# A change to a kernel

A Trainium2 kernel in raw Bass. Each change is traced through the code before it is run; then its result is given, and at the end why.

## The inputs

From the reference program:

~~~python
D_MODEL = 1024
BATCH = 1
SEQ = 256
DEPTH = 2
MOBA_HEADS = 8
HEAD_DIM = 64
MOBA_BLOCK = 256
MOBA_TOPK = 3
MOBA_Q_CHUNK = 16
MLA_HEADS = 8
MLA_Q_LORA = 384
MLA_KV_LORA = 256
MLA_NOPE = 64
MLA_ROPE = 32
MLA_V = 64
ROPE_THETA = 10000.0
DIFF_HEADS = 4
DIFF_QK = 64
DIFF_V = 2 * DIFF_QK
PLE_DIM = 256
Q_BLOCK = 128
NORM_EPS = 1e-5
NEG = -1e30
MOBA_W = MOBA_HEADS * HEAD_DIM
MLA_W = MLA_HEADS * MLA_V
DIFF_W = DIFF_HEADS * DIFF_V
DIFF_QK_W = DIFF_HEADS * 2 * DIFF_QK
IN_SIZES = (MOBA_W, MOBA_W, MOBA_W, MOBA_W,
            MLA_Q_LORA, MLA_KV_LORA, MLA_ROPE, MLA_W,
            DIFF_QK_W, DIFF_QK_W, DIFF_W, DIFF_W)
IN_WIDTH = sum(IN_SIZES)
N_BRANCH = 3
ALPHA = (2 * DEPTH) ** 0.25
BETA = (8 * DEPTH) ** -0.25
D_MIX = D_MODEL
GROUP_DIM = 64
W_A = D_MIX // 4
W_SSD = D_MIX // 2
W_CONF = D_MIX - W_A - W_SSD
A_CONV = 3
SSD_HEAD_DIM = 64
SSD_HEADS = W_SSD // SSD_HEAD_DIM
SSD_GROUPS = 2
SSD_STATE = 128
SSD_CONV = 4
SSD_CHUNK = 128
CONF_KERNEL = 31
def setup_inputs(seed=0):
    out = dict(first_inputs(seed))
    for name, value in second_inputs(seed + 1).items():
        if name != "x":
            out[name + "_2"] = value
    return out
def setup_inputs(seed=0):
    import zlib
    import numpy as np
    out = dict(_drawn_inputs(seed))
    spreads = {}
    factors = {'mla_q_norm_g': 8.0,
     'mla_kv_norm_g': 8.0,
     'diff_lambda': 2.862,
     'diff_subln_g': 8.0,
     'b_merge': 8.0,
     'conf_ln_g_2': 4.339,
     'conf_ln_b_2': 5.741,
     'norm_final_2': 8.107,
     'conv_ssd_b_2': 3.349,
     'ssd_norm_w_2': 3.432,
     'norm_ffn_2': 2.703}
    for name, (base, spread) in spreads.items():
        noise = np.random.default_rng([zlib.crc32(name.encode()), seed]).standard_normal(out[name].shape)
        drawn = base * np.exp(spread * noise) if base else spread * noise
        out[name] = __import__('jax').numpy.asarray(drawn.astype(out[name].dtype))
    for name, factor in factors.items():
        out[name] = (out[name] * factor).astype(out[name].dtype)
    return out
~~~

## The kernel

This version passes the check below. Parts that the changes do not touch are left out, as marked.

~~~python
from contextlib import ExitStack
import numpy as np
import concourse.bass as bass
from concourse import mybir
F32 = mybir.dt.float32
ACT = mybir.ActivationFunctionType
ALU = mybir.AluOpType
AX = mybir.AxisListType
P = 128
S = 256
TT = S // P
D = 1024
DT = D // P
# ... lines 14 to 26 left out
RING = 3
# ... lines 28 to 30 left out
SLOT = 2048
# ... lines 32 to 35 left out
LOG_EXP = "natural_log_exp_and_others"
# ... lines 37 to 41 left out
C_IDENT, C_DIST, C_MASK, C_TRI, C_MASKT, C_ROT, C_COS, C_SIN, C_LAM, C_DESC, C_IOTA, C_END = (
# ... lines 43 to 64 left out
    half = ROPE // 2
# ... lines 66 to 108 left out
        before = [i for i in range(g) if self.bank[i] == self.bank[g]]
# ... lines 110 to 113 left out
ORDER1 = [
    ("pt", "a"), ("pl0", "a"), ("pl1", "a"), ("pl2", "a"), ("pl3", "a"),
# ... lines 116 to 147 left out
assert N_UNITS1 % RING == 0
# ... lines 149 to 154 left out
KINDS1 = [["split" if name in SPLIT_WEIGHTS and cols in (256, 512) else "plain" for name, _, cols, _ in units]
# ... lines 156 to 165 left out
def half_of(unit, t, n=P):
    return unit.rearrange("p (k t n) -> p t k n", t=2, n=n)[:, t]
# ... lines 168 to 171 left out
def build_kernel(nc, a, out):
    ctx = ExitStack()
    with ctx:
# ... lines 175 to 178 left out
        def sem(name):
            return ctx.enter_context(nc.semaphore(name))
        def signal(name, per=0):
            return Signal(sem(name), per)
        bank = [ctx.enter_context(nc.psum_tensor(f"bank{i}", [P, 512], F32)) for i in range(8)]
        m0 = ExitStack()
        ring = sb("ring", [P, RING, SLOT], m0)
        whi = sb_r("weights_high", [P, 2, SLOT], m0)
        wlo = sb_r("weights_low", [P, 2, SLOT], m0)
        m0.close()
        ring_e = sb("ring_experts", [P, RING + 4, SLOT])
# ... lines 190 to 198 left out
        ident = cst[:, C_IDENT:C_IDENT + P]
# ... lines 200 to 241 left out
        peT = sc[:, :, :].rearrange("p m c -> p (m c)")[:, 0:2 * S].rearrange("p (k s) -> p k s", s=S)
# ... lines 243 to 310 left out
        xgh, xgl = (xgh0, xgh1), (xgl0, xgl1)
        wlast = rs2[:, :, :].rearrange("p a s -> p (a s)")
        lsum = over[:, 3, :]
        ewh = sb_r("expert_weights_high", [P, SPLITS_E, SLOT], m2)
        ewl = sb_r("expert_weights_low", [P, SPLITS_E, SLOT], m2)
        m2.close()
        landed = [signal(f"w_landed{i}", 16 * N_UNITS1 // RING) for i in range(RING)]
        landed_e = [signal(f"expert_w_landed{i}") for i in range(RING_E)]
        w_free = signal("w_slot_free", PLAIN1)
        eh_done, el_done, e_used = (signal(n, UNITS_E) for n in (
            "expert_w_high_done", "expert_w_low_done", "expert_unit_used"))
        hi_done, lo_done = (signal(n, 2 * len(SPLIT1)) for n in ("w_high_done", "w_low_done"))
        used = signal("split_half_used", len(SPLIT1))
        xh_ready, xl_ready = signal("x_high_ready", 4), signal("x_low_ready", 4)
        wo3_in, router_in = signal("last_out_weights_landed", 16), sem("router_weights_landed")
        h_part, hh_ready, hl_ready = (signal(n, 4) for n in ("h_tiles_ready", "h_high_ready", "h_low_ready"))
        first_units = N_UNITS1 * LAYERS
        def split_unit(layer, q):
            if q < len(SPLIT1):
                return layer * N_UNITS1 + SPLIT_AT[layer][q]
            if layer + 1 < LAYERS:
                return (layer + 1) * N_UNITS1 + SPLIT_AT[layer + 1][q - len(SPLIT1)]
            return first_units + split_at2[q - len(SPLIT1)]
        def unit_wait(eng, n):
            eng.wait_ge(landed[n % RING].h, 16 * (n // RING + 1))
        ident_in, cst_in, x_in = sem("identity_landed"), sem("constants_landed"), sem("x_landed")
        ones_set = sem("ones_set")
        x0_full = sem("x_transposed")
        x_ready = signal("x_ready", DT)
        par_in = signal("params_landed", 16)
        full = signal("group_full", sum(n not in STEPS for n, _ in ORDER1))
        dr_a = signal("drained_by_scalar", sum(o == "a" for _, o in ORDER1))
        dr_v = signal("drained_by_vector", sum(o == "v" for _, o in ORDER1))
        r2_ready = signal("r_gated", 4)
        G1 = Groups([x for x in ORDER1 if x[0] not in STEPS], full, {"a": dr_a, "v": dr_v, "r": r2_ready}, own=OWN1)
        nb = len(BATCHES)
        sc_full, sc_max, p_exp, p_ready, p_turned, pT_ready, pv_full, y_ready = (
            signal(n, nb) for n in ("scores_full", "scores_max", "probs_exp", "probs_ready",
                                    "probs_turned", "probsT_ready", "pv_full", "y_ready"))
        z_tanh = signal("z_tanh", 6)
        ms_std, ms_done = (signal(n, 1) for n in ("latent_std", "latent_normed"))
        dn_sq, dn_std = (signal(n, 1) for n in ("diff_squares", "diff_std"))
        gated = signal("branch_gated", 3)
        dt_neg, dt_w = signal("dt_neg_abs", 1), signal("dt_exp_plus_1", 1)
        lamp, lame = signal("lambda_sums", 1), signal("lambda_exp", 1)
        halfb = signal("half_bias", 1)
        rope_q, kroped, kall = signal("q_roped", 4), signal("k_roped", 1), signal("k_rope_spread", 1)
        mgd = signal("merged", 8)
        y_high, y_split = signal("branch_high", 3), signal("branch_low", 3)
        mh_ready, ml_ready = signal("merged_high_ready", 4), signal("merged_low_ready", 4)
        rh_ready, rl_ready = signal("r_high_ready", 4), signal("r_low_ready", 4)
# ... lines 362 to 367 left out
        def unit_view(slot, cols, k):
            return ring[:, slot, 0:k * cols].rearrange("p (k n) -> p k n", n=cols)
        def slot_e(u):
            return (u + RING) % RING_E
        def expert_unit(u, cols, k):
            return ring_e[:, slot_e(u), 0:k * cols].rearrange("p (k n) -> p k n", n=cols)
        def views(b, n=2):
            return bank[b][:, :].rearrange("p (t s) -> p t s", t=n)
# ... lines 376 to 389 left out
        assert (first_units + len(units2)) % RING == 0 and FFE % 512 == 0
        kinds2 = ["split" if name in ("w_in_2", "ffn_w_gate_2", "ffn_w_up_2", "ffn_w_down_2") and cols != 8 else "plain"
                  for name, _, _, cols, _ in units2]
# ... lines 393 to 400 left out
        wo3 = ring_e[:, RING + 3, :].rearrange("p (k n) -> p k n", n=256)
# ... lines 402 to 406 left out
        def slot_freed(n):
            if n < RING:
                return w_free.h, n + 1
            v = n - RING
            if kinds[v] == "plain":
                return w_free.h, RING + kinds[:v + 1].count("plain")
            return lo_done.h, 2 * kinds[:v + 1].count("split")
        OVER = TOP * S // (P + 1)
        def source(name, layer, c0, cols, k):
            if name in ("ffn_w_down_2",):
                return a[name][layer, c0:c0 + k * P, :].rearrange("(k p) n -> p k n", p=P)
            return a[name][layer, 0:k * P, c0:c0 + cols].rearrange("(k p) n -> p k n", p=P)
        block = ctx.enter_context(nc.Block())
        out_full, out_done = signal("out_rows_ready"), sem("out_written")
        full2 = signal("group2_full", len(ORDER2))
        d2a = signal("drained2_by_scalar", sum(o == "a" for _, o in ORDER2))
        d2v = signal("drained2_by_vector", sum(o == "v" for _, o in ORDER2))
        G2 = Groups(ORDER2, full2, {"a": d2a, "v": d2v}, BANKS2)
        rt_full = signal("router_full")
        over_ready = signal("over_list_ready")
        def unit_used(eng, turn, m, s=0):
            eng.wait_ge(e_used.h, turn * UNITS_E + s * 6 + (m + 1))
# ... lines 429 to 436 stand in the diff
                    src = {"p": "p", "w_a": "w_branch_a", "w_b": "w_branch_b", "w_c": "w_branch_c",
                           "w_pg": "w_ple_gate", "w_uq": "mla_w_uq", "w_ukv": "mla_w_ukv"}.get(name, name)
# ... lines 439 to 444 stand in the diff
                sp.wait_ge(*slot_freed(first_units + u))
                sp.dma_start(unit_view(u % RING, unit[3], unit[4]), source(*unit)).then_inc(
                    landed[u % RING].h, 16)
                if unit[0] == "w_out_2" and unit[2] == 512:
                    sp.wait_ge(full2.h, full2.at(unit[1], G2.index("z1") + 1))
                    sp.dma_start(wo3, source("w_out_2", unit[1], 768, 256, 8)).then_inc(wo3_in.h, 16)
            sp.dma_start(wr_flat, source("moe_router_2", 0, 0, 8, 8)).then_inc(router_in, 16)
            def load(turn, e, m, name, half, step, s=0):
                rows = a[name][0]
                if name == "moe_w_down_2":
                    dram = rows[bass.ds(e, 1), bass.ds(step * 512 + half * S, S), :]
                    view = expert_unit(m, 1024, 2)
                else:
                    dram = rows[bass.ds(e, 1), half * 512:half * 512 + 512, bass.ds(step * 512, 512)]
                    view = expert_unit(m, 512, 4)
                if not (isinstance(turn, int) and turn * UNITS_E + m < RING_E):
                    sp.wait_ge(el_done.h, turn * UNITS_E + s * 6 + (m - RING_E + 1))
                sp.dma_start(view, dram.rearrange("o (k p) n -> p (o k) n", p=P)).then_inc(
                    landed_e[slot_e(m)].h, 16)
            def expert(turn, e, ahead=None, done=0):
                with sp.Fori(0, HS - 1 - done) as s:
                    for j, (name, half) in enumerate(STEP_E):
# ... lines 467 to 475 left out
            sp.wait_ge(full2.h, full2.at(1, G2.index("ab") + 1))
            for m in range(3):
                load(0, 0, m, *FIRST_E[m], 0)
            sp.wait_ge(full2.h, full2.at(1, G2.index("wo0") + 1))
            load(0, 0, 3, *FIRST_E[3], 0)
            sp.wait_ge(full2.h, full2.at(1, G2.index("wo1") + 1))
            load(0, 0, 4, "moe_w_gate_2", 0, 1)
            sp.wait_ge(full2.h, full2.at(1, G2.index("wo2") + 1))
# ... lines 484 to 487 left out
            with sp.Fori(1, EXPERTS - 1) as e:
                expert(e, e, e + 1)
            expert(EXPERTS - 1, EXPERTS - 1)
            sp.wait_ge(over_ready.h, 1)
            n_over = sp.value_load(over_n[0:1, 0:1], min_val=0, max_val=OVER)
            with sp.Fori(0, OVER) as k:
                with sp.If(n_over > k):
                    e = sp.value_load(over_n[0:1, bass.ds(k + 1, 1)], min_val=0, max_val=EXPERTS - 1)
# ... lines 496 to 498 left out
            for n in range(4):
                sp.wait_ge(out_full.h, n + 1)
                sp.dma_start(out[0, n // 2 * P:(n // 2 + 1) * P, n % 2 * 512:n % 2 * 512 + 512],
                             h[:, 2 * n:2 * n + 2, :].rearrange("p a s -> p (a s)")).then_inc(out_done, 16)
            sp.wait_ge(out_done, 16 * 4)
# ... lines 504 to 516 left out
        pad0, eps_set = sem("pads_cleared"), sem("eps_set")
# ... lines 518 to 539 left out
        def _(pe):
# ... lines 541 to 547 left out
            def split_project(b, slot, lo_at, x, count):
                wh, wl = (w[:, slot, :].rearrange("p (k n) -> p k n", n=S) for w in (whi, wlo))
                for t in range(2):
                    pe.wait_ge(lo_done.h, lo_at + t)
                    cols = slice(t * P, (t + 1) * P)
                    for kk in range(DT):
                        mm(views(b)[:, t, :], wh[:, kk, cols], x[0][:, kk, :], kk == 0, False)
                        mm(views(b)[:, t, :], wh[:, kk, cols], x[1][:, kk, :], False, False)
                        ins = mm(views(b)[:, t, :], wl[:, kk, cols], x[0][:, kk, :], False, kk == DT - 1)
                    ins.then_inc((used if t == 0 else count).h, 1)
            def split_project_first(b, slot, lo_at, x, count, wait_high, wait_low):
                wh, wl = (w[:, slot, :].rearrange("p (k n) -> p k n", n=S) for w in (whi, wlo))
                pe.wait_ge(lo_done.h, lo_at + 1)
                for kk in range(DT):
                    if kk % 2 == 0:
                        wait_high(kk // 2)
                    for t in range(2):
                        cols = slice(t * P, (t + 1) * P)
                        mm(views(b)[:, t, :], wh[:, kk, cols], x[0][:, kk, :], kk == 0 and t == 0, False, share=True)
                        mm(views(b)[:, t, :], wl[:, kk, cols], x[0][:, kk, :], False, False, share=True)
# ... lines 568 to 575 left out
            def split_half(b, half, slot, lo_at, x, count):
                wh, wl = (w[:, slot, :].rearrange("p (k n) -> p k n", n=512) for w in (whi, wlo))
                pe.wait_ge(lo_done.h, lo_at + half)
                for t in range(2):
                    cols = slice(half * S + t * P, half * S + (t + 1) * P)
                    for kk in range(4):
                        mm(views(b)[:, t, :], wh[:, kk, cols], x[0][:, kk, :], kk == 0, False)
                        mm(views(b)[:, t, :], wh[:, kk, cols], x[1][:, kk, :], False, False)
                        ins = mm(views(b)[:, t, :], wl[:, kk, cols], x[0][:, kk, :], False, kk == 3)
                    if t == 1:
                        ins.then_inc(count.h, 1)
                    elif half == 0:
                        ins.then_inc(used.h, 1)
            def split_values(b, slot, lo_at, x, count):
                wh, wl = (w[:, slot, :].rearrange("p (k n) -> p k n", n=S) for w in (whi, wlo))
                pe.wait_ge(lo_done.h, lo_at + 1)
                for t in range(TT):
                    rows = slice(t * P, (t + 1) * P)
                    for kk in range(DT):
                        mm(views(b)[:, t, :], x[0][:, kk, rows], wh[:, kk, :], kk == 0, False)
                        mm(views(b)[:, t, :], x[1][:, kk, rows], wh[:, kk, :], False, False)
                        ins = mm(views(b)[:, t, :], x[0][:, kk, rows], wl[:, kk, :], False, kk == DT - 1)
                    ins.then_inc((used if t == 0 else count).h, 1)
            def keep_busy(b, count):
# ... lines 600 to 615 stand in the diff
                    at = unit[0]
                    unit[0] += 1
                    u, before = TAKEN1[layer][at], TAKEN1[layer][at - 1]
                    assert KINDS1[layer][u] == kind
                    owed[0] = w_free if at and KINDS1[layer][before] == "plain" else None
                    return u
                def take(cols, k):
                    u = turn_to("plain")
                    s = landed[u % RING]
                    pe.wait_ge(s.h, s.at(layer, 16 * (u // RING + 1)))
                    return unit_view(u % RING, cols, k)
                def take_split(name, x=(xh, xl)):
                    turn_to("split")
                    q = splits[0]
                    splits[0] += 1
                    assert SPLIT1[q] == name
                    return q % 2, lo_done.at(layer, 2 * q + 1), x, full
                def begin(name):
                    g = G1.index(name)
                    if g < BANKS and layer:
                        G1.wait_drained(pe, layer - 1, [n for n, b in zip(G1.names, G1.bank) if b == g][-1])
                    return G1.wait_bank(pe, layer, name)
# ... lines 638 to 646 left out
                def scores(n):
# ... lines 648 to 660 left out
                    def qk(m):
# ... lines 662 to 664 left out
                        part = slice(HD * (m % 2), HD * (m % 2) + HD)
# ... lines 666 to 676 left out
                def turn(n):
                    pe.wait_ge(p_ready.h, p_ready.at(layer, n + 1))
                    maps = 2 if BATCHES[n][0] == "diff" else 4
                    for b, c0 in ((4, 256), (5, 0), (6, 128)):
                        for m in range(maps):
                            ins = pe.transpose(bank[b][:, m * P:(m + 1) * P], sc[:, m, c0:c0 + P], ident)
# ... lines 683 to 705 left out
                for name, who in ORDER1:
# ... lines 707 to 714 left out
                    elif name == "mc2":
                        w = take(160, 8)
                        b = begin(name)
                        for kk in range(8):
                            mm(views(b)[:, 0, :], w[:, kk, 0:P], xT[:, kk, :], kk == 0, kk == 7)
                        for kk in range(8):
                            ins = mm(views(b)[HD:MLA_D, 1, :], w[:, kk, P:P + ROPE], xT[:, kk, :],
                                     kk == 0, kk == 7)
                        ins.then_inc(full.h, 1)
                    elif name == "ms":
                        G1.wait_drained(pe, layer, "mc2")
                        b = begin(name)
                        for kk in range(3):
                            mm(views(b)[:, 0, :], ONES[Q_LORA], gates[:, kk, :], kk == 0, kk == 2)
                        for kk in range(2):
                            ins = mm(views(b)[:, 1, :], ONES[KV_LORA], gates[:, 3 + kk, :], kk == 0, kk == 1)
                        ins.then_inc(full.h, 1)
                    elif name == "pt":
                        w = take(256, 2)
                        b = begin(name)
                        for kk in range(2):
                            for t in range(TT):
# ... lines 737 to 742 stand in the diff
                            w = take(1024, 2)
                            G1.wait_drained(pe, layer, "pt")
                        project(name, w[:, :, 256 * j:256 * j + 256], peT, 2)
                    elif name[:2] == "uq":
                        if name == "uq0":
                            pe.wait_ge(ms_done.h, ms_done.at(layer, 1))
                        project(name, take(192, 3), cn, 3, m=MLA_D)
                    elif name[:1] == "r":
                        if name == "rk":
                            G1.wait_drained(pe, layer, "mc2")
                            src, width = kr[0:MLA_D, :], S
                        else:
                            j = int(name[2])
                            G1.wait_drained(pe, layer, f"uq{j}")
                            src, width = qb[0:MLA_D, 2 * j:2 * j + 2, :], 2 * S
                        b = begin(name)
                        mm(bank[b][0:MLA_D, 0:width], cst[0:MLA_D, C_ROT:C_ROT + MLA_D], src,
                           True, True).then_inc(full.h, 1)
                    elif name[:2] == "kn":
                        j = int(name[2])
                        if j == 0:
                            w = take(1024, 2)
# ... lines 765 to 810 left out
                    else:
                        if name == "aq0":
                            if layer == 0:
                                pe.wait_ge(cst_in, 16)
# ... lines 815 to 820 left out
            keep_busy(7, 10)
# ... lines 822 to 830 left out
            def take(cols, k):
                u = turn_to("plain")
                unit_wait(pe, first_units + u)
                return unit_view(u % RING, cols, k)
# ... lines 835 to 842 left out
            def mixer(m):
# ... lines 844 to 854 left out
                def out_first(j):
# ... lines 856 to 865 left out
                    outs[j] = unit_view(u % RING, 256, 8)
# ... lines 867 to 874 left out
                for name, _ in ORDER2:
                    if name == "ms":
# ... lines 877 to 879 left out
                        keep_busy(7, 8)
# ... lines 881 to 906 left out
                    elif name[:2] == "xt":
# ... lines 908 to 911 left out
                        for kk in range(4):
                            ins = pe.transpose(bank[b][:, kk * P:(kk + 1) * P], xc[:, kk, t * P:(t + 1) * P], ident)
# ... lines 914 to 971 left out
            def norm(n):
# ... lines 973 to 979 left out
                if n < 3:
                    keep_busy(7, 4 if n == 1 else 14)
                if n > 1:
                    pe.wait_ge(nrm["h"].h, n - 1)
            def down(slot, lo_at, h_at, x):
                wh, wl = (w[:, slot, :].rearrange("p (k n) -> p k n", n=D) for w in (whi, wlo))
                for half in range(2):
                    pe.wait_ge(lo_done.h, lo_at + half)
                    if half == 0:
                        pe.wait_ge(ff_h.h, h_at)
                    for t in range(half, DT, 2):
                        cols = slice(t * P, (t + 1) * P)
                        for kk in range(2):
                            mm(views(4 + t // 2)[:, half, :], wh[:, kk, cols], hfh[:, x, kk, :], False, False, share=True)
                            mm(views(4 + t // 2)[:, half, :], wh[:, kk, cols], hfl[:, x, kk, :], False, False, share=True)
                            ins = mm(views(4 + t // 2)[:, half, :], wl[:, kk, cols], hfh[:, x, kk, :], False, False,
# ... lines 996 to 1034 left out
            for t in range(TT):
                for half in range(2):
                    for kk in range(4):
                        ins = pe.transpose(bank[4 + 2 * t + half][:, kk * P:(kk + 1) * P],
                                           h[:, 4 * half + kk, t * P:(t + 1) * P], ident)
# ... lines 1040 to 1048 left out
            def gather(pair, part, buf, banks=(6, 7)):
                if part == 0:
                    pe.wait_ge(picked.h, picked.at(pair, 2))
                for n, b in enumerate(banks):
                    for kk in range(2):
                        k = 4 * part + 2 * n + kk
                        for t in range(TT):
                            cols = slice(k * P, (k + 1) * P)
                            mm(bank[b][:, kk * S:(kk + 1) * S], htokh[:, t, cols], pick[:, buf, t, :], t == 0, False)
                            ins = mm(bank[b][:, kk * S:(kk + 1) * S], htokl[:, t, cols], pick[:, buf, t, :], False,
                                     t == TT - 1)
                    ins.then_inc(xg_full.h, 1)
            def turn_places(turn, pair, buf, half):
                pe.wait_ge(picked.h, picked.at(pair, half + 1))
                pe.wait_ge(gates_in.h, gates_in.at(pair, half + 1))
                slots = slice(half * P, half * P + P)
                for t in range(TT):
                    pe.transpose(bank[5][:, t * P:(t + 1) * P], pick[:, buf, t, slots].bitcast(F32), ident)
# ... lines 1067 to 1078 left out
            def x_of(side):
                buf, half = side
                slots = slice(half * P, half * P + P)
# ... lines 1082 to 1095 left out
            def down_e(turn, m, half, s=0, first=False):
                wh, wl = (w[:, m % SPLITS_E, :].rearrange("p (k n) -> p k n", n=D) for w in (ewh, ewl))
                pe.wait_ge(eh_done.h, turn * UNITS_E + s * 6 + (m + 1))
                for kk in range(2):
                    for n in range(2):
                        cols = slice(n * 512, n * 512 + 512)
                        mm(bank[3 + n][:, :], hdTh[:, 2 * half + kk, :], wh[:, kk, cols], first and kk == 0, False,
                           share=True)
                        mm(bank[3 + n][:, :], hdTl[:, 2 * half + kk, :], wh[:, kk, cols], False, False, share=True)
# ... lines 1105 to 1110 left out
            def turn_hidden(turn, q):
                pe.wait_ge(mo_h.h, turn * HS + (q + 1))
                for c in range(4):
                    ins = pe.transpose(bank[2][:, c * P:(c + 1) * P], hd[:, c * P:(c + 1) * P], ident)
# ... lines 1115 to 1199 left out
            for half in range(2):
                pe.wait_ge(comb.h, comb.at(n_over + (EXPERTS - 1), 2 * half + 2))
                for t in range(TT):
                    for kk in range(4):
                        ins = pe.transpose(bank[1 + 2 * half + t][:, kk * P:(kk + 1) * P],
                                           xT[:, 4 * half + kk, t * P:(t + 1) * P], ident)
                    ins.then_inc(fin_full.h, 1)
        @block.scalar
        def _(act):
# ... lines 1209 to 1212 left out
            def split(slot, landed_at, q_slot, free, halves=(0, 1), width=P):
                act.wait_ge(landed[slot].h, landed_at)
                for t in halves:
                    if free:
                        free(t)
                    copy(half_of(whi[:, q_slot, :], t, width), half_of(ring[:, slot, :], t, width)).then_inc(
                        hi_done.h, 1)
            act.wait_ge(eps_set, 3)
            def split1(layer, q, halves=(0, 1)):
                n = split_unit(layer, q)
# ... lines 1223 to 1225 left out
                    elif layer:
                        turn, before = layer - 1, SPLIT1[q - 2]
                    else:
                        return
                    if half_width(before) == S:
                        other = half_width((SPLIT1 + SPLIT1)[q]) != S
                        G1.wait_full(act, turn, before[:2] + str(int(before[2]) + (1 if other else t)))
                    elif half_width((SPLIT1 + SPLIT1)[q]) == S:
                        G1.wait_full(act, turn, before)
                    elif t == 0 and before[1] != "v":
                        act.wait_ge(used.h, layer * len(SPLIT1) + q - 1)
                    else:
                        G1.wait_full(act, turn, before)
                split(n % RING, 16 * (n // RING + 1), q % 2, free, halves, half_width((SPLIT1 + SPLIT1)[q]))
            def drain(layer, name, dst, scale=1.0, rows=slice(0, P)):
                b = G1.wait_full(act, layer, name)
                copy(dst, views(b)[rows], scale).then_inc(dr_a.h, 1)
            def drain_ple(layer, j):
                drain(layer, f"pl{j}", pleT[:, 2 * j:2 * j + 2, :])
            def inv_std(dst, src, e, log, at_log):
                fn(dst, src, ACT.Ln, bias=eps[:, e:e + 1]).then_inc(log, 1)
                act.wait_ge(log, at_log)
# ... lines 1248 to 1257 stand in the diff
            def layer_body(layer):
                def exps(n):
                    act.wait_ge(sc_max.h, sc_max.at(layer, n + 1))
                    for m in range(4):
                        fn(sc[:, m, 0:S], sc[:, m, 0:S], ACT.Exp, bias=nmax[:, m:m + 1],
                           accum_out=psum_[:, m:m + 1])
                        ins = fn(sc[:, m, S:384], sc[:, m, S:384], ACT.Exp, bias=nmax[:, 4 + m:5 + m],
                                 accum_out=psum_[:, 4 + m:5 + m])
                    ins.then_inc(p_exp.h, 1)
                def take_turned(n):
                    act.wait_ge(p_turned.h, p_turned.at(layer, n + 1))
                    maps = 2 if BATCHES[n][0] == "diff" else 4
                    for i, b in enumerate((4, 5, 6)):
                        ins = copy(pT[:, 0:maps, i * P:(i + 1) * P],
                                   bank[b][:, 0:maps * P].rearrange("p (m q) -> p m q", m=maps))
                    ins.then_inc(pT_ready.h, 1)
                def take_y(n):
                    kind, b = BATCHES[n]
                    act.wait_ge(pv_full.h, pv_full.at(layer, n + 1))
                    t0 = {"moba": 0, "mla": 4, "diff": 8}[kind] + 2 * b
                    copy(y[:, t0:t0 + 2, :], views(7)).then_inc(y_ready.h, 1)
                def after(name, halves=(0, 1)):
# ... lines 1280 to 1285 left out
                def branch_high(n, c):
                    part = slice(4 * c, 4 * c + 4)
# ... lines 1288 to 1305 left out
                drain(layer, "aq0", aqk[:, 0:2, :], scale)
                after("aq1")
                drain(layer, "aq1", aqk[:, 2:4, :], scale)
# ... lines 1309 to 1311 left out
                drain(layer, "av0", av[:, :, 0:S])
                after("av1")
                drain(layer, "av1", av[:, :, S:512])
# ... lines 1315 to 1317 left out
                drain(layer, "dq0", dqk[:, 0:2, :], scale)
                after("dq1")
                drain(layer, "dq1", dqk[:, 2:4, :], scale)
# ... lines 1321 to 1328 left out
                drain(layer, "dv0", dv[:, :, 0:S])
                after("dv1")
                drain(layer, "dv1", dv[:, :, S:512])
# ... lines 1332 to 1341 left out
                act.preload_act_table_set(LOG_EXP)
# ... lines 1343 to 1352 left out
                for j in range(4):
                    drain(layer, f"uq{j}", qb[0:MLA_D, 2 * j:2 * j + 2, :], MLA_D ** -0.5, slice(0, MLA_D))
                for j in range(4):
                    drain(layer, f"kn{j}", kb[0:HD, 2 * j:2 * j + 2, :], 1.0, slice(0, HD))
# ... lines 1357 to 1377 left out
                act.preload_act_table_set(LOG_EXP)
# ... lines 1379 to 1433 left out
                act.preload_act_table_set(LOG_EXP)
# ... lines 1435 to 1437 left out
                if ahead:
                    drain(layer + 1, "pt", peT)
# ... lines 1440 to 1459 left out
            def split2(i, free, times=0, halves=(0, 1)):
                n = first_units + split_at2[i]
                split(n % RING, times + 16 * (n // RING + 1), i % 2, free, halves)
# ... lines 1463 to 1488 left out
            def mixer(m):
# ... lines 1490 to 1495 left out
                act.preload_act_table_set(LOG_EXP)
# ... lines 1497 to 1561 left out
                act.preload_act_table_set(LOG_EXP)
# ... lines 1563 to 1570 left out
            def norm(n):
# ... lines 1572 to 1575 left out
                act.preload_act_table_set(LOG_EXP)
# ... lines 1577 to 1710 left out
            act.preload_act_table_set(LOG_EXP)
# ... lines 1712 to 1730 left out
        def _(dve):
            link_at = [0, 0]
            def tt_(dst, x, z, op):
                return nc.vector.tensor_tensor(dst, x, z, op)
# ... lines 1735 to 1745 left out
            def layer_body(layer):
                def drain(name, dst):
                    b = G1.wait_full(dve, layer, name)
                    nc.vector.tensor_copy(dst, views(b)).then_inc(dr_v.h, 1)
# ... lines 1750 to 1778 left out
                    b = G1.wait_full(dve, layer, name)
                    dve.wait_ge(z_tanh.h, z_tanh.at(layer, k + 1))
                    stt(zs[:, 2 * k:2 * k + 2, :], tmp[:, i, :].rearrange("p (t s) -> p t s", t=2), 1.0,
                        views(b), ALU.add, ALU.mult).then_inc(dr_v.h, 1)
                def gate(c):
                    stt(y[:, 4 * c:4 * c + 4, :], zs[:, 4 * c:4 * c + 4, :], 0.5, y[:, 4 * c:4 * c + 4, :],
                        ALU.mult, ALU.mult).then_inc(gated.h, 1)
                def branch_low(n, c):
                    part = slice(4 * c, 4 * c + 4)
                    dve.wait_ge(y_high.h, y_high.at(layer, n))
                    tt_(yl[:, part, :], y[:, part, :], yh[:, part, :].bitcast(F32), ALU.subtract).then_inc(y_split.h, 1)
                def pair_low(dst, b, high, ready, done, j):
                    pair = slice(2 * j, 2 * j + 2)
                    dve.wait_ge(ready.h, ready.at(layer, j + 1))
                    tt_(dst[:, pair, :], views(b), high[:, pair, :].bitcast(F32), ALU.subtract).then_inc(done.h, 1)
                def x_low(i):
                    dve.wait_ge(xh_ready.h, xh_ready.at(layer, i + 1))
                    pair = slice(2 * i, 2 * i + 2)
                    tt_(xl[:, pair, :], xT[:, pair, :], xh[:, pair, :].bitcast(F32), ALU.subtract).then_inc(
                        xl_ready.h, 1)
                for i in range(4):
                    dve.wait_ge(x_ready.h, x_ready.at(layer, 2 * i + 2))
                    nc.vector.tensor_copy(xh[:, 2 * i:2 * i + 2, :], xT[:, 2 * i:2 * i + 2, :]).then_inc(
# ... lines 1802 to 1807 stand in the diff
                dve.wait_ge(par_in.h, par_in.at(layer, par_in.per))
                ts(par2[:, 0:24], par[:, P_BM:P_BM + 24], 0.5).then_inc(halfb.h, 1)
                ts(par2[:, 24:25], par[:, P_SUB:P_SUB + 1], par[:, P_LAM + 1:P_LAM + 2])
                lv = par[:, P_LQK:P1_END].rearrange("p (a b d) -> p a b d", b=2, d=HD)
                link(tt_(lam_p[:, :, :], lv[:, :, 0, :], lv[:, :, 1, :], ALU.mult))
                nc.vector.tensor_reduce(lam[:, 0:2], lam_p[:, :, :], AX.X, ALU.add).then_inc(lamp.h, 1)
                drain("dk0", dqk[:, 4:6, :])
                dve.wait_ge(lame.h, lame.at(layer, 1))
                link(tt_(lam[:, 3:4], lam[:, 1:2], lam[:, 0:1], ALU.subtract))
                link(tt_(lam[:, 2:3], lam[:, 3:4], par[:, P_LAM:P_LAM + 1], ALU.subtract))
                drain("dk1", dqk[:, 6:8, :])
                softmax(1)
                softmax(2)
                dve.wait_ge(ms_std.h, ms_std.at(layer, 1))
                for t in range(5):
                    ins = stt(cn[:, t, :], cq[:, t, :], par[:, P_GQ + t:P_GQ + t + 1], rstd[:, int(t >= 3), :],
                              ALU.mult, ALU.mult)
                ins.then_inc(ms_done.h, 1)
                silu2("az0", 0, 0)
                softmax(3)
                def rope(name, dst, j):
                    b = G1.wait_full(dve, layer, name)
                    n = 1 if name == "rk" else 2
                    r = slice(HD, MLA_D)
# ... lines 1832 to 1898 left out
                for j in range(4):
                    pair = slice(2 * j, 2 * j + 2)
                    tt_(r1[:, pair, :], merged[:, pair, :], views(b)[:, 0:1, :].broadcast_to([P, 2, S]),
                        ALU.subtract).then_inc((centred if j < 3 else dr_v).h, 1)
# ... lines 1903 to 1908 left out
            def low_part(k, n):
                dve.wait_ge(hh_ready.h, hh_ready.at(k, n + 1))
                pair = slice(2 * n, 2 * n + 2)
                tt_(hl[:, pair, :], h[:, pair, :], hh[:, pair, :].bitcast(F32), ALU.subtract).then_inc(
                    hl_ready.h, 1)
            def low2(i, t):
                n = first_units + split_at2[i]
                dve.wait_ge(hi_done.h, 2 * (first_splits + i) + t + 1)
                tt_(half_of(wlo[:, i % 2, :], t), half_of(ring[:, n % RING, :], t),
                    half_of(whi[:, i % 2, :], t).bitcast(F32), ALU.subtract).then_inc(lo_done.h, 1)
            def mixer(m):
                def drain(name):
                    return G2.wait_full(dve, m, name)
# ... lines 1922 to 1937 left out
                def conv(dsts, srcs, cols, bias, k0, k1):
                    for k in range(k0, k1):
                        for n, (dst, src, c, bb) in enumerate(zip(dsts, srcs, cols, bias)):
# ... lines 1941 to 1974 left out
                def gate_z(j):
                    b = drain(f"z{j}")
                    dve.wait_ge(z_t.h, z_t.at(m, j + 1))
                    stt(sz[:, 2 * j:2 * j + 2, :], ta[:, j], 1.0, views(b), ALU.add, ALU.mult).then_inc(d2v.h, 1)
                def masked(g):
                    b = drain(f"cb{g}")
# ... lines 1981 to 1989 left out
                def values(t):
                    b = drain(f"xt{t}")
# ... lines 1992 to 1994 left out
                def state_out(j):
                    b = drain(f"ys{j}")
# ... lines 1997 to 2001 left out
                dve.wait_ge(lo_done.h, 2 * (first_splits + m * SPLITS_M + 2))
                low("xb0")
                dve.wait_ge(pad0, 3)
                b = drain("gv")
# ... lines 2006 to 2015 left out
                b = drain("dt")
# ... lines 2017 to 2039 left out
                b = drain("ax")
# ... lines 2041 to 2067 left out
                b = drain("ab")
# ... lines 2069 to 2076 left out
                b = drain("cp")
                dve.wait_ge(vlink.h, vlink.at(LAYERS, link_at[0]))
                tt_(gc[:, :, :], gc[:, :, :], views(b), ALU.add).then_inc(d2v.h, 1)
                b = drain("cm")
                tt_(gc[:, :, :], gc[:, :, :], views(b)[:, 0:1, :].broadcast_to([P, 2, S]), ALU.subtract).then_inc(d2v.h, 1)
# ... lines 2082 to 2091 left out
                for j in range(4):
                    b = drain(f"wo{j}")
# ... lines 2094 to 2120 left out
            def gate_up(step, half, b):
# ... lines 2122 to 2129 left out
                tt_(hfl[:, half], hf[:, half], hfh[:, half].bitcast(F32), ALU.subtract).then_inc(ff_h.h, 1)
# ... lines 2131 to 2143 left out
            def low(turn, m, s=0):
                dve.wait_ge(eh_done.h, turn * UNITS_E + s * 6 + (m + 1))
                tt_(ewl[:, m % SPLITS_E, :], ring_e[:, slot_e(m), :], ewh[:, m % SPLITS_E, :].bitcast(F32),
                    ALU.subtract).then_inc(el_done.h, 1)
# ... lines 2148 to 2161 left out
            tt_(lg[:, :, 5, 0:1], lg[:, :, 4, 1:2], lg[:, :, 4, 0:1], ALU.subtract).then_inc(rt_top.h, 1)
            tt_(chosen[:, :, :], lg[:, :, 1, :], lg[:, :, 3, :], ALU.add).then_inc(rt_mask.h, 1)
            for n in range(4):
                dve.wait_ge(htok_ready.h, n + 1)
                part = slice((n % 2) * 512, (n % 2) * 512 + 512)
                tt_(htokl[:, n // 2, part], bank[4 + n][:, :], htokh[:, n // 2, part].bitcast(F32), ALU.subtract).then_inc(
# ... lines 2168 to 2185 left out
            def turned_low(turn, q):
                dve.wait_ge(hT_high.h, turn * HS + (q + 1))
                tt_(hdTl[:, :, :], views(2, 4), hdTh[:, :, :].bitcast(F32), ALU.subtract).then_inc(hT_ready.h, 1)
            def gathered_low(pair, part, buf, banks=(6, 7)):
                for n, b in enumerate(banks):
                    dve.wait_ge(xg_ready.h, xg_ready.at(pair, 2 * part + n + 1))
                    k = slice(4 * part + 2 * n, 4 * part + 2 * n + 2)
                    tt_(xgl[buf][:, k, :], views(b), xgh[buf][:, k, :].bitcast(F32), ALU.subtract).then_inc(
                        xgl_ready.h, 1)
            def result_low(turn):
                for n in range(2):
                    dve.wait_ge(ye_high.h, ye_high.at(turn, n + 1))
                    stt(yel[n][:, :], bank[3 + n][:, :], gcol[:, 0:1], yeh[:, n * 512:n * 512 + 512].bitcast(F32),
                        ALU.mult, ALU.subtract).then_inc(ye_done.h, 1)
# ... lines 2200 to 2308 left out
                dve.wait_ge(last_std.h, t + 1)
                for half in range(2):
                    n = 2 * t + half
                    stt(h[:, 2 * n:2 * n + 2, :].rearrange("p a s -> p (a s)"), bank[1 + 2 * half + t][:, :], lsum[:, 3 * t:3 * t + 1],
                        wlast[:, half * 512:half * 512 + 512], ALU.mult, ALU.mult).then_inc(out_full.h, 1)
        @block.gpsimd
        def _(pool):
            nc.gpsimd.memset(eps[:, 0:1], 1e-5).then_inc(eps_set, 1)
            nc.gpsimd.memset(eps[:, 1:2], 1e-6).then_inc(eps_set, 1)
            nc.gpsimd.memset(eps[:, 2:3], 4e-5).then_inc(eps_set, 1)
            nc.gpsimd.memset(ones[:, 0], 1.0 / D).then_inc(ones_set, 1)
            nc.gpsimd.memset(ones[:, 1], 1.0 / Q_LORA).then_inc(ones_set, 1)
            nc.gpsimd.memset(ones[:, 2], 1.0 / KV_LORA).then_inc(ones_set, 1)
            nc.gpsimd.memset(ones[:, 3], 1.0 / P).then_inc(ones_set, 1)
            nc.gpsimd.memset(zeros[:, 0:256], 0.0).then_inc(w_free.h, RING)
            nc.gpsimd.memset(kr[0:HD, :], 0.0).then_inc(ones_set, 1)
            nc.gpsimd.memset(zeros[:, 256:512], 0.0).then_inc(ones_set, 1)
            def low(slot, q_slot, hi_at, width=P):
                for t in range(2):
                    pool.wait_ge(hi_done.h, hi_at + t)
                    nc.gpsimd.tensor_tensor(half_of(wlo[:, q_slot, :], t, width), half_of(ring[:, slot, :], t, width),
                                            half_of(whi[:, q_slot, :], t, width).bitcast(F32), ALU.subtract).then_inc(
                        lo_done.h, 1)
# ... lines 2332 to 2341 stand in the diff
                n = first_units + split_at2[i]
                low(n % RING, i % 2, times + (2 * (first_splits + i) + 1))
            for m in range(LAYERS):
                if m == 0:
                    pool.wait_ge(x_ready.h, b1_end)
                    nc.gpsimd.memset(gp[:, :, 0:CONF_TAPS - 1], 0.0).then_inc(pad0, 1)
                    nc.gpsimd.memset(ap_[:, :, 0:A_TAPS - 1], 0.0).then_inc(pad0, 1)
                    nc.gpsimd.memset(xp[:, :, 0:SSD_TAPS - 1], 0.0).then_inc(pad0, 1)
                else:
                    pool.wait_ge(x_up.h, 4)
                pool.dma_start(q2[:, :], a["params2"][m, :, :]).then_inc(par2_in.h, 16)
                pool.wait_ge(halved.h, halved.at(m, 1))
                for k in range(CONF_PE):
                    for t in range(2):
                        c = Q_CC + CONF_TAPS * t + CONF_TAPS - CONF_PE + k
                        ins = nc.gpsimd.tensor_scalar(diag[:, k, t, :], ident, q2[:, c:c + 1], None, ALU.mult)
                ins.then_inc(diag_ready.h, 1)
                if m == 0:
                    pool.wait_ge(lo_done.h, 2 * (first_splits + len(SPLIT2) + 2))
                    for g in range(2, FFN_HEAD + 2):
                        low2(len(SPLIT2) + g)
                    with pool.Fori(0, FF_LOOP) as jj:
                        for g in range(FFN_HEAD + 2, FFN_HEAD + 8):
# ... lines 2365 to 2409 left out
~~~

## The check

Each version is built for the chip and then run in the instruction-level simulator with its race detector on. The run must end, and the outputs must be finite and agree with the reference within bounds. A version can fail by a data race, a semaphore race, a deadlock, NaN or inf, wrong values, a read of memory that it has not written, or a refusal by the build. The simulator fills memory that was never written with NaN and refuses most reads of bytes that still belong to an earlier tile.

## Change 1, to the kernel above

~~~diff
--- before.py
+++ after.py
@@ -429,8 +429,11 @@
         @block.sync
         def _(sp):
             sp.dma_start(cst[:, 0:P], a["cst"][:, 0:P]).then_inc(ident_in, 16)
-            sp.dma_start(y[:, 0:DT, :].rearrange("p (t a) s -> p t (a s)", t=TT),
-                         a["x"][0].rearrange("(t p) d -> p t d", p=P)).then_inc(x_in, 16)
+            def load_x(half):
+                cols = slice(half * 512, half * 512 + 512)
+                sp.dma_start(y[:, 0:DT, :].rearrange("p (t a) s -> p t (a s)", t=TT)[:, :, cols],
+                             a["x"][0].rearrange("(t p) d -> p t d", p=P)[:, :, cols]).then_inc(x_in, 16)
+            load_x(0)
             for layer in range(LAYERS):
                 for u, (name, c0, cols, k) in enumerate(UNITS1[layer]):
                     sp.wait_ge(*slot_freed(layer * N_UNITS1 + u))
@@ -439,6 +442,8 @@
                     dram = a[src][layer, 0:k * P, c0:c0 + cols] if name != "p" else a["p"][layer, 0, :, :]
                     sp.dma_start(unit_view(u % RING, cols, k), dram.rearrange("(k p) n -> p k n", p=P)).then_inc(
                         landed[u % RING].h, 16)
+                    if layer == 0 and u == 0:
+                        load_x(1)
                     if layer == 0 and u == RING - 1:
                         sp.dma_start(cst[:, P:], a["cst"][:, P:]).then_inc(cst_in, 16)
             for u, unit in enumerate(units2):
@@ -600,16 +605,18 @@
                 for _ in range(count):
                     pe.matmul(bank[b][:, :], zeros[:, 0:P], zeros[:, :], start=True, stop=True)
             pe.wait_ge(ones_set, 6)
-            keep_busy(0, 22)
+            keep_busy(0, 7)
             pe.wait_ge(ident_in, 16)
-            pe.wait_ge(x_in, 16)
             xtok = y[:, 0:DT, :].rearrange("p (t a) s -> p t (a s)", t=TT)
-            for b in range(4):
-                for t in range(2):
-                    for tt in range(TT):
-                        ins = pe.transpose(views(4 + b)[:, t, tt * P:(tt + 1) * P],
-                                           xtok[:, tt, (2 * b + t) * P:(2 * b + t + 1) * P], ident)
-                ins.then_inc(x0_full, 1)
+            def turn_x(half):
+                pe.wait_ge(x_in, 16 * half + 16)
+                for b in (2 * half, 2 * half + 1):
+                    for t in range(2):
+                        for tt in range(TT):
+                            ins = pe.transpose(views(4 + b)[:, t, tt * P:(tt + 1) * P],
+                                               xtok[:, tt, (2 * b + t) * P:(2 * b + t + 1) * P], ident)
+                    ins.then_inc(x0_full, 1)
+            turn_x(0)
             def layer_body(layer):
                 unit, splits = [0], [0]
                 def turn_to(kind):
@@ -737,6 +744,9 @@
                                 ins = pe.transpose(views(b)[:, kk, t * P:(t + 1) * P],
                                                    w[:, t, kk * P:(kk + 1) * P], ident)
                         ins.then_inc(full.h, 1)
+                        if layer == 0:
+                            turn_x(1)
+                            keep_busy(0, 2)
                     elif name[:2] == "pl":
                         j = int(name[2])
                         if j == 0:
@@ -1248,10 +1258,12 @@
                 return fn(dst, dst, ACT.Exp, scale=-0.5)
             def drained_at(layer, name):
                 return dr_a.at(layer, G1.nth(G1.index(name)))
+            act.preload_act_table_set(LOG_EXP)
             for b in range(4):
+                if b == 2:
+                    drain(0, "pt", peT)
                 act.wait_ge(x0_full, b + 1)
                 copy(xT[:, 2 * b:2 * b + 2, :], views(4 + b)).then_inc(x_ready.h, 2)
-            drain(0, "pt", peT)
             split1(0, 0)
             for j in range(4):
                 drain_ple(0, j)
@@ -1802,6 +1814,11 @@
                         xh_ready.h, 1)
                 for i in range(4):
                     x_low(i)
+                if layer == 0:
+                    for t in range(2):
+                        dve.wait_ge(hi_done.h, t + 1)
+                        tt_(half_of(wlo[:, 0, :], t), half_of(ring[:, split_unit(0, 0) % RING, :], t),
+                            half_of(whi[:, 0, :], t).bitcast(F32), ALU.subtract).then_inc(lo_done.h, 1)
                 drain("ak0", aqk[:, 4:6, :])
                 drain("ak1", aqk[:, 6:8, :])
                 softmax(0)
@@ -2332,10 +2349,10 @@
             def low1(layer, q):
                 low(split_unit(layer, q) % RING, q % 2, 2 * (layer * len(SPLIT1) + q) + 1,
                     half_width((SPLIT1 + SPLIT1)[q]))
-            low1(0, 0)
             for layer in range(LAYERS):
                 pool.wait_ge(x_ready.h, x_ready.at(layer, DT))
                 pool.dma_start(par[:, :], a["params1"][layer, :, :]).then_inc(par_in.h, 16)
+                pool.wait_ge(lo_done.h, 2)
                 for q in range(1, len(SPLIT1) + (1 if layer + 1 < LAYERS else 2)):
                     low1(layer, q)
             def low2(i, times=0):
~~~

### Trace

**Step 1. The hunks.**
- Sync prologue: the single x load becomes `load_x(half)`, which moves 512 of the 1024 columns of `y` viewed as token-major x. Both halves do `.then_inc(x_in, 16)`. `load_x(0)` stays in place.
- Sync unit loop: `load_x(1)` is issued after the DMA of unit 0 of layer 0.
- PE prologue: `keep_busy(0, 22)` becomes `keep_busy(0, 7)`. The transposes move into `turn_x(half)`, which waits `x_in` at 16 or 32, writes banks 4,5 or 6,7 and increments `x0_full`.
- PE group "pt": at layer 0, `turn_x(1)` and `keep_busy(0, 2)` follow the increment of `full`.
- Scalar: a table preload is added, and `drain(0, "pt", peT)` moves between b = 1 and b = 2.
- Vector: the low part of split unit 0 is computed here, with two increments of `lo_done`.
- Pool: `low1(0, 0)` is dropped and `pool.wait_ge(lo_done.h, 2)` is added per layer.

**Step 2. Shapes of the x halves.**
`y[:, 0:DT, :]` with DT = 8 and S = 256 gives 2048 elements per partition, viewed as (t=2, 1024). Half 0 takes columns 0..511 of each t and half 1 takes 512..1023. The DRAM side is `[p, t, d]` with the same column slice, so both sides are [128, 2, 512]. The innermost run is contiguous and the partition is dim 0, so the operands are legal.

`turn_x(0)` runs b = 0, 1 and reads columns (2b+t)*128 for 0..3, that is 0..511. `turn_x(1)` runs b = 2, 3 and reads 512..1023. Each half reads only its own columns. `x0_full` still rises 1, 2, 3, 4 in PE order.

**Step 3. What meets `x_in` >= 16?**
Sync issue order is: identity DMA; `load_x(0)` (+16 on `x_in`); then for u = 0 `sp.wait_ge(*slot_freed(0))`, which is `w_free` >= 1; the DMA of unit 0 (+16 on `landed[0]`); `load_x(1)` (+16 on `x_in`).

Does anything make `load_x(1)` wait for `load_x(0)` to land? `slot_freed(0)` returns `w_free.h, 1`. That is raised by Pool's `memset(zeros[:, 0:256], 0.0).then_inc(w_free.h, RING)`, which follows eps and ones memsets and has no link to x. No sync instruction waits on `x_in`. Both loads can therefore be in flight together on one semaphore.

The Trainium skill, on DMA, states that each of up to 16 engines posts its own part of the increment, and that two DMAs in flight on one semaphore let a wait for the first multiple of 16 pass before the first has landed. It also says that completion is not FIFO per issuing engine, so sharing the sync queue does not rescue the order. For example, 12 increments from half 0 and 4 from half 1 make 16.

The PE then runs `pe.wait_ge(x_in, 16 * half + 16)` with half = 0, so it waits for 16. Two different sets of increments can meet that wait, and the transposes into banks 4 and 5 may read columns 0..511 of `y` before they are written. The other wait, 32, is the total of both and is sound. The former code had one DMA on `x_in`, so its wait for 16 was the total. This is a semaphore race, and a read of `y` hangs on it.

**Step 4. Which bank does "pt" hold while `keep_busy(0, 2)` runs?**
`keep_busy` issues `pe.matmul(bank[b][:, :], ..., start=True, stop=True)`, so with b = 0 it writes all 512 columns of bank 0 with zeros.

The bank table is in left-out lines, OWN1 included. However, `begin` takes, for g < BANKS, the last group whose `b == g`, which makes sense only if the first groups sit in bank g. "pt" heads ORDER1, and its own increment of `full` suggests it is in G1 at index 0, which points to bank 0.

Scalar's `drain(0, "pt", peT)` waits only for `full`, then reads `views(b)`. PE does `ins.then_inc(full.h, 1)`, then `turn_x(1)` (waiting `x_in` >= 32), then `keep_busy(0, 2)`. The first PE wait on that drain is `G1.wait_drained(pe, layer, "pt")` in pl0, which comes afterwards. If "pt" is in bank 0, nothing orders the zero write against the read, which is a data race that could also zero `peT`. It comes after the wait for 32, and so later than the wait of step 3.

**Step 5. Does the new Scalar order deadlock?**
Scalar copies b = 0, 1 after `x0_full` 1 and 2, both from `turn_x(0)`. It then drains "pt", which needs unit 0 and the identity, and then copies b = 2, 3 after `x0_full` 3 and 4 from `turn_x(1)`. `turn_x(1)` waits only for `x_in` 32, and sync issues `load_x(1)` without needing PE. There is no cycle. Scalar's drain count is unchanged, with "pt" still its first `dr_a` increment.

**Step 6. `lo_done` and the move to Vector.**
Vector waits `hi_done` 1 and 2, raised by `split1(0, 0)` on Scalar after the x copies, and these depend on no later Vector work in the printed lines. It raises `lo_done` to 2.

Pool waits `lo_done` >= 2 before `low1(0, 1)`, so Pool's increments come after both of Vector's. At layer 1 the wait for 2 is met already. The values 1..2 for q = 0 and 3 on for q = 1 match `lo_done.at(layer, 2 * q + 1)`. Two engines raise this semaphore, but the wait orders them.

The operands match Pool's old ones: two SBUF tensors starting at partition 0 and fp32 bitcasts. The default width P assumes unit 0 is 256 wide; its line is left out.

**Step 7. Overwrites of `y` and banks 6, 7.**
`y` is next written by `take_y` after attention, and by then the PE transposes have long been waited for through `x0_full`. Banks 6 and 7 are written by `turn_x(1)` before the scores and pv groups and read by Scalar at b = 2, 3. The added preload repeats a call used elsewhere and touches no buffer.

**Step 8. Weighing.**
Two faults stand. The earlier one is the wait for 16 on `x_in`, which two unordered DMAs can satisfy. It rests wholly on printed lines, and its second increment lands before `keep_busy(0, 2)` can run. The bank 0 overwrite is likely too, but rests on a left-out bank table and is met later. The forecast is a semaphore race on `x_in`, with a data race on bank 0 as the alternative.

Verdict before the run: it fails with a semaphore race (chance of passing: 7 in 100).

### Result

The version failed with a semaphore race.

~~~text
SemaphoreRace: PE (I-835) waits for semaphore $125 x_landed >= 16, which can be met by SP (I-53) (incremented it to 16) and also by SP (I-56) (incremented it to 32): on hardware the wait may pass after either.
~~~

## Trying a fix

Step 3 found this: SP I-53 and I-56 are the two `load_x` halves, and PE I-835 is `turn_x(0)` waiting for 16 on `x_landed`. Each half needs its own semaphore. Step 4's likely overwrite of "pt" is mended too, by padding a different bank.

~~~diff
--- before.py
+++ after.py
@@ -335,4 +335,5 @@
             eng.wait_ge(landed[n % RING].h, 16 * (n // RING + 1))
         ident_in, cst_in, x_in = sem("identity_landed"), sem("constants_landed"), sem("x_landed")
+        x_rest_in = sem("x_rest_landed")
         ones_set = sem("ones_set")
         x0_full = sem("x_transposed")
@@ -433,5 +434,6 @@
                 cols = slice(half * 512, half * 512 + 512)
                 sp.dma_start(y[:, 0:DT, :].rearrange("p (t a) s -> p t (a s)", t=TT)[:, :, cols],
-                             a["x"][0].rearrange("(t p) d -> p t d", p=P)[:, :, cols]).then_inc(x_in, 16)
+                             a["x"][0].rearrange("(t p) d -> p t d", p=P)[:, :, cols]).then_inc(
+                    (x_in, x_rest_in)[half], 16)
             load_x(0)
             for layer in range(LAYERS):
@@ -610,5 +612,5 @@
             xtok = y[:, 0:DT, :].rearrange("p (t a) s -> p t (a s)", t=TT)
             def turn_x(half):
-                pe.wait_ge(x_in, 16 * half + 16)
+                pe.wait_ge((x_in, x_rest_in)[half], 16)
                 for b in (2 * half, 2 * half + 1):
                     for t in range(2):
@@ -747,5 +749,5 @@
                         if layer == 0:
                             turn_x(1)
-                            keep_busy(0, 2)
+                            keep_busy((b + 1) % 4, 2)
                     elif name[:2] == "pl":
                         j = int(name[2])
~~~

Each wait for 16 now counts the whole increment of one DMA. The padding matmuls write one of banks 0 to 3 other than the bank of "pt", and no earlier group of layer 0 is waiting there to be drained. One more semaphore is taken out of the 256 on the core, of which some are reserved, and the left-out lines may use many. The default width in Vector's new low part rests on a left-out unit width. Both risks look small. Chance of passing: 85 in 100.

The patched version passed the check.

The run confirms that the patched version passes; it was not run on a chip. Giving each half of x its own semaphore cures the fault and keeps both loads in flight together, so nothing of the change is given up. A wait on `x_in` before `load_x(1)` would also do, but gives up that overlap. The bank edit was not tested alone, and its need rests on the left-out bank table.

## Why change 1 failed

A wait for a count shows that one DMA has landed only if no other mix of increments can reach that count. The rule comes from the message, and the Trainium skill's page on DMA supports it: engines post their parts of the 16 separately. Before the change, the single x load on `x_in` protected the wait for 16.

By that page a chip could be harmed too: the first transposes could read columns of `y` not yet landed. Not run.

The trace in hindsight. The forecast of a semaphore race was right. Step 3 decided it, and its mix of 12 and 4 is possible, since 128 partitions use 16 engines.

Step 4 rested on the left-out bank table for putting "pt" in bank 0, and said so. Step 6 assumed the width of the first split unit, which it called unit 0 and whose line is not printed, and step 7 the banks of later groups.

The failing run settles only the `x_in` doubt, since it stopped there. The possible overwrite by `keep_busy(0, 2)` was never run without the `x_in` fault: the patched version uses `keep_busy((b + 1) % 4, 2)`, which avoids the bank of "pt" whatever its number. Its pass does not show whether the old line raced.

To carry over. When one DMA is split into several that may be in flight together, check every wait on their semaphore: the wait is sound only if each increment that it does not count is ordered after the wait, or after the increments that it counts. Issue from one queue does not give that order.
